# Transformer layers with softmax, gated linear and retention attention, and feed-forward blocks

A Trainium2 kernel in raw Bass, and a series of changes to it. Each change is traced through the code, then its result is given.

Python code appends instructions to five queues, `PE`, `V`, `A`, `G` and `SP`, and each signalling `op` returns a semaphore token that later operations can wait on. SP loads weight slabs into two `stage` buffers; `prepare` lets Activation write a rounded `hi` part and the Vector engine a `lo` remainder into a ring of slots, and `product` adds three matmuls per k tile into a PSUM bank. Banks 0 to 3 rotate through `next_bank`, banks 4 to 7 serve scores, transposes and reductions, and `free[b]` holds the token of the last user that the next writer must wait for. Attention runs as generators in `background`, stepped by `tick()` between the matmuls of the large products, while `after_ticks` and `owed` postpone short chains. `last_three` overlaps the end of a layer normalisation with the last weight pieces of one product and the first three of the next.

## The inputs

The reference program's inputs, by name, type and shape:

~~~text
x: float32 [1, 512, 1024]
norm1_g: float32 [1, 1024]
w_in: float32 [1, 1024, 6672]
moba_q_norm_g: float32 [1, 64]
moba_k_norm_g: float32 [1, 64]
t5_bias: float32 [32, 8]
gla_gate_up: float32 [1, 16, 512]
gla_gate_bias: float32 [1, 512]
gla_out_norm_g: float32 [1, 256]
w_branch_moba: float32 [1, 512, 1024]
w_branch_gla: float32 [1, 1024, 1024]
w_out: float32 [1, 1024, 1024]
norm2_g: float32 [1, 1024]
w_up: float32 [1, 1024, 4096]
w_down: float32 [1, 4096, 1024]
w_in_2: float32 [2, 1024, 3592]
w_out_2: float32 [2, 1024, 1024]
w_ff1_2: float32 [2, 1024, 4096]
w_ff2_2: float32 [2, 4096, 1024]
ln1_g_2: float32 [2, 1024]
ln1_b_2: float32 [2, 1024]
ln2_g_2: float32 [2, 1024]
ln2_b_2: float32 [2, 1024]
b_forget_2: float32 [2, 8]
ret_gn_g_2: float32 [2, 4, 128]
~~~

## The kernel

This version passes the check below. Parts that the changes do not touch are left out, as marked.

~~~python
from contextlib import ExitStack
import numpy as np
import concourse.bass as bass
from concourse import mybir
F32 = mybir.dt.float32
F32R = mybir.dt.float32r
BF16 = mybir.dt.bfloat16
U32 = mybir.dt.uint32
ALU = mybir.AluOpType
ACT = mybir.ActivationFunctionType
AX = mybir.AxisListType
KB = 1024
S = 512
NEG = -1.0e30
C_ID, C_BLK, C_GM, C_CM, C_COS, C_SIN, C_DEC, C_OH, C_END = 0, 128, 256, 384, 512, 1024, 1536, 3584, 4224
V_G1, V_G2, V_MQ, V_MK, V_GB, V_GO, V_LN1G, V_LN1B, V_LN2G, V_LN2B, V_RG, V_BF, V_T5, V_END = (
    0, 8, 16, 17, 18, 22, 24, 40, 56, 72, 88, 96, 98, 106)
def constants():
    c = np.zeros((128, C_END), np.float32)
    p = np.arange(128)
    c[:, C_ID:C_ID + 128] = np.eye(128)
    c[:, C_BLK:C_BLK + 128] = (p[:, None] // 64 == p[None, :] // 64) / 64.0
# ... lines 23 to 49 left out
    def __init__(self, handle):
        self.h, self.n = handle, 0
class Queue:
    def __init__(self, sem):
        self.sem, self.ops, self.seen = sem, [], {}
    def op(self, fn, *waits, sem=None, inc=1, signal=True):
        need = {}
        for s, v in flat(waits):
            if v > self.seen.get(s, 0):
                need[s] = max(need.get(s, 0), v)
        self.seen.update(need)
        s = (sem or self.sem) if signal else None
        if s:
            s.n += inc
        self.ops.append((list(need.items()), fn, s, inc))
        return (s, s.n) if s else None
# ... lines 66 to 72 left out
def build(nc, xT, w_in, gate_up, w_bm, w_bg, w_out, w_up, w_down, w_in2, w_out2, w_ff1, w_ff2,
          consts, params, out, vrev, cneg):
    ctx = ExitStack()
    with ctx:
        base = -(-nc.sbuf_base // 64) * 64
        def at(name, off_kb, shape, dt=F32):
            return nc.alloc_sbuf_tensor_at(name, shape, dt, offset=base + int(off_kb * KB))
        def sem(name):
            return Sem(ctx.enter_context(nc.semaphore(name)))
        PE, V, A, G, SP = (Queue(sem(n)) for n in ("s_pe", "s_dve", "s_act", "s_pool", "s_sp"))
# ... lines 83 to 107 left out
        H = at("H", g0 + 12, [128, 8, S])
# ... lines 109 to 112 left out
        banks = [ctx.enter_context(nc.psum_tensor(f"ps{i}", [128, 512], F32)) for i in range(8)]
        free = [None] * 8
        def done(*queues):
            return [(q.sem, q.sem.n) for q in queues]
# ... lines 117 to 133 left out
        def cols(src, c0, c1, k0=0, k1=8):
            for c in range(c0, c1, 256):
                slab(src, k0, k1, c, min(c + 256, c1), "T")
        def values(src, c0, c1):
            for c in range(c0, c1, 512):
                for k in (0, 4):
                    slab(src, k, k + 4, c, c + 512, "V")
# ... lines 141 to 160 left out
        for L in range(2):
# ... lines 162 to 173 left out
            for g in range(4):
                cols(w_ff1[L], 1024 * g, 1024 * g + 1024)
                cols(w_ff2[L], 0, 1024, 8 * g, 8 * g + 8)
        st_landed, st_free = {}, [None, None]
        w_tok, w_free, slot = {}, [None] * 7, {}
        state = {"slab": 0, "prep": 0, "use": 0, "bank": 0, "ahead": 3}
        ring_free = [0, 1, 2, 3]
        def load_slab():
            n = state["slab"]
            if n == len(slabs):
                return
            state["slab"] += 1
            for part, (v, nk, ncol, o) in enumerate(slabs[n]):
                if n == 0 and part:
                    t_x.append(load_x(0))
                dst = stage[n % 2][:, o:o + nk * ncol].rearrange("p (k c) -> p k c", k=nk)
                st_landed[n, part] = SP.op(lambda e, dst=dst, v=v: e.dma_start(dst, v), st_free[n % 2],
                                           sem=s_first if n == 0 and part else s_st[n % 2], inc=16)
            if n:
                for k in range(part):
                    st_landed[n, k] = st_landed[n, part]
        def widen(t):
            for u in (4, 5, 6):
                w_free[u] = t
                ring_free.append(u)
            state["ahead"] = 6
        def narrow():
            ring_free[:] = [u for u in ring_free if u < 4]
            state["ahead"] = 3
        def release(i, t):
            w_free[slot[i]] = t
            if slot[i] < 4 or state["ahead"] > 3:
                ring_free.append(slot[i])
        def prepare():
            i = state["prep"]
            if i == len(pieces) or not ring_free:
                return
            state["prep"] += 1
            u = slot[i] = ring_free.pop(0)
            n, part, (k0, k1, c0, c1), last = pieces[i]
            _, nk, ncol, o = slabs[n][part]
            src = stage[n % 2][:, o:o + nk * ncol].rearrange("p (k c) -> p k c", k=nk)[:, k0:k1, c0:c1]
            size = (k1 - k0) * (c1 - c0)
            m = c1 - c0
            if m <= 16:
                both = wh[u][:, 0:8 * (32 + m)].rearrange("p (k c) -> p k c", k=8)
                hi, lo = both[:, :, 0:m], both[:, :, 32:32 + m]
            else:
                hi, lo = (w[u][:, 0:size].rearrange("p (k c) -> p k c", k=k1 - k0) for w in (wh, wl))
            t_hi = A.op(lambda e: e.activation(hi, src, ACT.Copy), st_landed[n, part], w_free[u], sem=s_whi)
            t_lo = V.op(lambda e: e.tensor_tensor(lo, src, hi.bitcast(F32), ALU.subtract),
                          st_landed[n, part], t_hi, w_free[u], sem=s_wlo)
            if m <= 16:
                t_lo = [t_lo, V.op(lambda e: e.memset(both[:, :, m:32].bitcast(F32), 0.0), w_free[u], sem=s_wlo)]
            w_tok[i] = (both if m <= 16 else hi, lo, t_hi, t_lo)
            if last:
                st_free[n % 2] = [t_hi, t_lo]
                load_slab()
        def piece(ahead=None, more=0):
            i = state["use"]
            state["use"] += 1
            most = max(state["prep"] + 1 + (i + 1) % 2, i + 1) + more
            while state["prep"] < min(i + (ahead or state["ahead"]) + more, len(pieces), most) and ring_free:
                prepare()
            return i, w_tok[i]
        class Act:
            def __init__(self, hi, lo):
                self.hi, self.lo, self.t, self.free = hi, lo, [None] * 8, None
        P, Q = Act(Phi, Plo), Act(Qhi, Qlo)
        def product(o, w, k, c, x, kx, first, last, *waits, tok=slice(0, S), t_x=None):
            hi, lo, t_hi, t_lo = w
            PE.op(lambda e: e.matmul(o, hi[:, k, c], x.hi[:, kx, tok], start=first, stop=False),
                  t_hi, t_x or x.t[kx], list(waits), signal=False)
            PE.op(lambda e: e.matmul(o, hi[:, k, c], x.lo[:, kx, tok], start=False, stop=False), signal=False)
            return PE.op(lambda e: e.matmul(o, lo[:, k, c], x.hi[:, kx, tok], start=False, stop=last),
                         t_lo, sem=s_wpe, signal=last)
        def next_bank():
            b = state["bank"] % 4
            state["bank"] += 1
            return b
        def gemm(x, nk, evac, more=0):
            i, w = piece(more=more)
            width = w[0].shape[2]
            for c0 in range(0, width, 128):
                m = min(128, width - c0)
                b = next_bank()
                o = banks[b][0:m, :]
                for k in range(nk):
                    t = product(o, w, k, slice(c0, c0 + m), x, k, k == 0, k == nk - 1, free[b] if k == 0 else None)
                    tick()
                free[b] = evac(o, t)
            x.free = t
            release(i, t)
        def gemm_thin(x, dst, wait):
            i, (w, _, t_hi, t_lo) = piece()
            n, b = w.shape[2], next_bank()
            m = n - 32
            for k in range(8):
                for v in (x.hi, x.lo):
                    last = k == 7 and v is x.lo
                    t = PE.op(lambda e, k=k, v=v, last=last: e.matmul(
                        banks[b][0:n, :], w[:, k, :], v[:, k, :], start=(k == 0 and v is x.hi), stop=last),
                        t_hi, t_lo, x.t[k], free[b] if k == 0 else None, sem=s_wpe, signal=last)
                tick()
            x.free = t
# ... lines 279 to 282 left out
        def gemm_pair(x, evac0, evac1, order=range(8), between=None):
            two = [(piece(), next_bank()) for _ in range(2)]
            for n, k in enumerate(order):
                for (i, w), b in two:
                    t = product(banks[b][:, :], w, k, slice(0, 128), x, k, n == 0, n == 7, free[b] if n == 0 else None)
                    if n == 7:
                        release(i, t)
                        x.free = t
                        free[b] = t
                    tick()
            if between:
                between()
            for ((i, w), b), evac in zip(two, (evac0, evac1)):
                free[b] = evac(banks[b][:, :], free[b])
        def gemm_tok(x, evac):
            first = state["bank"]
            for q in range(4):
                i, (hi, lo, t_hi, t_lo) = piece()
                for n in range(4):
                    b = (first + n) % 4
# ... lines 303 to 311 left out
                        t = PE.op(lambda e, k=k, kk=kk, sl=sl, o=o, lo=lo: e.matmul(o, x.hi[:, kk, sl], lo[:, k, :],
                                                                                    start=False, stop=(kk == 7)),
                                  t_lo, sem=s_wpe, signal=(k == 1))
                        tick()
                    if q == 3:
                        free[b] = evac(n, banks[b][:, :], t)
                release(i, t)
                x.free = t
        background, pace = [], [0.0, 0.0]
        def step_background():
            while background:
                try:
                    next(background[0])
                    return
                except StopIteration:
                    background.pop(0)
        pending = []
        def after_ticks(n, f):
            pending.append([n, f])
        def tick():
# ... lines 332 to 336 left out
            pace[1] += pace[0]
            while pace[1] >= 1.0:
                pace[1] -= 1.0
                step_background()
        def later(*what):
            for f in what:
                for _ in range(3):
                    yield
                f()
# ... lines 346 to 350 left out
        def finish_background():
            while background:
                step_background()
# ... lines 354 to 366 left out
        def load_x(k):
            return SP.op(lambda e: e.dma_start(H[:, 2 * k:2 * k + 2, :], xv[:, 2 * k:2 * k + 2, :]),
                         sem=s_c[k], inc=16)
# ... lines 370 to 420 left out
        def first_scale():
            rms_scale(t_acc)
            for i in range(4):
                t_m = PE.op(lambda e, i=i: e.matmul(banks[5][:, i:i + 1], accq[:, 128 * i:128 * i + 128],
                                                    onec[:, 0:1], start=True, stop=True), t_acc)
            t = A.op(lambda e: e.activation(rcol[:, 4:8], banks[5][:, 0:4], ACT.Ln, bias=epsc), t_m)
            free[5] = t
            t_rtok.append(A.op(lambda e: e.activation(rtok, rcol[:, 4:8], ACT.Exp, scale=-0.5), t))
        Eb = [at(f"E{i}", g0 + 10 + 2 * i, [128, S]) for i in range(2)]
        val = [at(f"val{i}", g0 + 14 + 2 * i, [128, S]) for i in range(2)]
        def pair_ring(name, off):
            return [[at(f"{name}{what}{i}", off + 2 * n + 6 * i, [128, S], F32R)
                     for n, what in enumerate(("qs", "kh", "kl"))] for i in range(2)]
        ring = [pair_ring(f"m{p}", g0 + 18 + 12 * p) for p in range(2)]
        vv = at("vv", g0 + 42, [128, 4, 8, 128], F32R)
        pS = [at(f"pS{i}", g0 + 58 + 2 * i, [128, S]) for i in range(4)]
        PT = [at(f"PT{i}", g0 + 66 + 6.5 * i, [128, 13, 128], F32R) for i in range(2)]
        ym = at("ym", g0 + 84, [128, 4, S])
        gqk = at("gqk", 80, [128, 8, S])
        gv = at("gv", 96, [128, 4, 1024])
        nm, sm, ri = stat[:, 0:32], stat[:, 32:64], stat[:, 64:96]
        def t5_bias():
            rev = at("rev", g0 + 69, [128, 640])
            t = []
            for b, c in ((6, 0), (7, 320)):
                t_m = PE.op(lambda e, b=b, c=c: e.matmul(banks[b][:, 0:320], lhs[:, :], oh[:, c:c + 320], start=True,
                                                         stop=True), t_l, t_oh, free[b])
                t.append(V.op(lambda e, b=b, c=c: e.tensor_copy(rev[:, c:c + 320], banks[b][:, 0:320]), t_m))
                free[b] = t[-1]
            many = bass.AP(tensor=rev[:, :].tensor, offset=0, ap=[[640, 128], [0, 8], [1, 640]])
            return G.op(lambda e: e.dma_start(vrev.rearrange("h (a b) c -> (h a) b c", b=8), many), t, sem=s_c[8], inc=16)
        s_E = [sem(f"s_E{i}") for i in range(2)]
        t_E, E_free = {}, {}
        def load_E(h, *waits):
            src = bass.AP(tensor=vrev.tensor, offset=vrev.offset + 127 + h * 128 * 640, ap=[[639, 128], [1, S]])
            t_E[h] = G.op(lambda e: e.dma_start(Eb[h % 2][:, :], src), list(waits), sem=s_E[h % 2], inc=16)
        def to_sb(dst, t_r):
            def f(o, t, dst=dst):
                return V.op(lambda e: e.tensor_tensor(dst, o, rB[0:o.shape[0], :], ALU.mult), t, t_r)
            return f
        def hp(h):
            return slice(64 * (h % 2), 64 * (h % 2) + 64)
        s_dup = [[sem(f"s_dup{p}{i}") for i in range(2)] for p in range(2)]
        class Heads:
            def __init__(self, ring):
                self.ring, self.t, self.last_score = ring, {}, {}
            def ready(self, h):
                return h > 7 or len(self.t.get(h, ())) == 2
            def tiles(self, h):
                return self.ring[h // 2 % 2][h % 2]
# ... lines 471 to 476 left out
            def queries(self, j, src, t, sc, *waits):
                wait = [self.room(j), list(waits)]
                ts = []
                for h in (2 * j, 2 * j + 1):
                    qs, r, other = self.tiles(h)[0], hp(h), hp(h + 1)
                    hi, x = qs[r, :], src[r, :]
                    t1 = A.op(lambda e, hi=hi, x=x: e.activation(hi, x, ACT.Copy, scale=sc), t, wait)
                    t2 = V.op(lambda e, hi=hi, x=x, qs=qs, other=other: e.scalar_tensor_tensor(
                        out=qs[other, :], in0=x, scalar=sc, in1=hi.bitcast(F32), op0=ALU.mult, op1=ALU.subtract), t1, t)
# ... lines 486 to 502 left out
        val_free = [None, None]
        owed = []
        def settle():
            while owed:
                owed.pop(0)()
        def qk_square(heads, m, t_in):
            v, s = val[m % 2], sq[m % 2]
            t = A.op(lambda e: e.activation(s[:, :], v[:, :], ACT.Square), t_in, sq_free[m % 2])
            after_ticks(7, lambda: qk_mean(heads, m, t))
        def qk_mean(heads, m, t):
            s = sq[m % 2]
            if m < 2:
                settle()
            b = 7 if m < 2 else next_bank()
            t = PE.op(lambda e: e.matmul(banks[b][:, :], blk, s[:, :], start=True, stop=True), t, free[b], t_const)
            sq_free[m % 2] = free[b] = t
            owed.append(lambda: qk_scale(heads, m, t, b))
            after_ticks(2, settle)
        def qk_scale(heads, m, t, b):
            j, v, s = m // 2, val[m % 2], sq[m % 2]
            t = A.op(lambda e: e.activation(tB[:, :], banks[b][:, :], ACT.Ln, bias=epsc), t, rb_free[0])
            free[b] = t
            t = A.op(lambda e: e.activation(s[:, :], tB[:, :], ACT.Exp, scale=-0.5), t)
            rb_free[0] = t
            gain = prm[:, V_MK:V_MK + 1] if m % 2 else mqs
            t = V.op(lambda e: e.scalar_tensor_tensor(out=v[:, :], in0=v[:, :], scalar=gain, in1=s[:, :],
                                                      op0=ALU.mult, op1=ALU.mult), t)
            sq_free[m % 2] = t
            if m % 2:
                val_free[1] = heads.keys(j, v, t, t_xread)
            else:
                val_free[0] = heads.queries(j, v, t, 1.0, t_xread)
        def softmax_heads(heads, vv, t_v, bias_of, finished):
            t_max, t_exp, t_ri, t_pt, t_norm, biases = {}, {}, {}, {}, {}, {}
            hi_T, lo_T = PT
            def bias_for(n):
                if n < 32:
                    biases[n] = bias_of(n // 4, n % 4)
            def scores(n):
                if n >= 32:
                    return
                h, i = n // 4, n % 4
                w, sb, p, c = 128 * (i + 1), 4 + n % 2, pS[n % len(pS)], n
                bias, t_b = biases[n]
                qs, kh, kl = heads.tiles(h)
                q = qs[:, 128 * i:128 * i + 128]
# ... lines 549 to 557 left out
            def exponentials(n):
                if n >= 32:
                    return
                w, p, c = 128 * (n % 4 + 1), pS[n % len(pS)], n
                t_exp[n] = A.op(lambda e: e.activation(p[:, 0:w], p[:, 0:w], ACT.Exp, bias=nm[:, c:c + 1], scale=-1.0,
                                                       accum_out=sm[:, c:c + 1]), t_max[n])
            def reciprocals(n):
                if 0 <= n < 32:
                    t_ri[n] = V.op(lambda e: e.reciprocal(ri[:, n:n + 1], sm[:, n:n + 1]), t_exp[n])
            def normalise(n):
                if 0 <= n < 32:
                    w, p = 128 * (n % 4 + 1), pS[n % len(pS)]
                    t_norm[n] = A.op(lambda e: e.activation(p[:, 0:w], p[:, 0:w], ACT.Copy, scale=ri[:, n:n + 1]), t_ri[n])
            def turn(n):
                h, i = n // 4, n % 4
                w, p = 128 * (i + 1), pS[n % len(pS)]
                t = t_norm[n]
                for j in range(i + 1):
                    t2 = PE.op(lambda e, j=j: e.transpose(banks[6][:, 128 * j:128 * j + 128],
                                                          p[:, 128 * j:128 * j + 128], ident), t, free[6])
                pS_free[n % len(pS)] = t2
                hi, lo = (x[:, i:4 * i + 1:3, :] for x in (hi_T, lo_T))
                src = banks[6][:, 0:w].rearrange("p (j q) -> p j q", j=i + 1)
                t = A.op(lambda e: e.activation(hi, src, ACT.Copy), t2, PT_free[0])
                t2 = V.op(lambda e: e.tensor_tensor(lo, src, hi.bitcast(F32), ALU.subtract), t, t2)
                free[6] = [t, t2]
                t_pt.setdefault(h, []).append([t, t2])
            def weigh(h):
                o = banks[7][:, :]
                for j in range(4):
                    for x in (hi_T, lo_T):
                        last = j == 3 and x is lo_T
                        t = PE.op(lambda e, j=j, x=x, last=last: e.matmul(
                            o[:, 128 * j:S], vv[:, j, h, :], x[:, 4 * j:3 * j + 4, :].rearrange("p b c -> p (b c)"),
                            start=(j == 0 and x is hi_T), stop=last), t_pt[h], t_v, free[7], signal=last)
                PT_free[0] = free[7] = t
                def end():
                    free[7] = finished(h, o, t)
                owed.append(end)
            bias_for(0)
            bias_for(1)
            for n in range(-3, 32):
                while not heads.ready((n + 3) // 4):
                    yield
                normalise(n + 1)
                settle()
                scores(n + 3)
                bias_for(n + 5)
                yield
                settle()
                if n >= 4 and n % 4 == 0:
                    weigh(n // 4 - 1)
                if n >= 0:
                    turn(n)
                exponentials(n + 3)
                reciprocals(n + 2)
                yield
            settle()
            yield
            weigh(7)
            yield
            settle()
        def split_values(vv, b, o, t, sc, *waits):
            o8 = o.rearrange("p (h d) -> p h d", h=8)
            hi, lo = vv[:, b, :, 0:64], vv[:, b, :, 64:128]
            t1 = A.op(lambda e: e.activation(hi, o8, ACT.Copy, scale=sc), t, list(waits))
            t2 = V.op(lambda e: e.scalar_tensor_tensor(out=lo, in0=o8, scalar=sc, in1=hi.bitcast(F32),
                                                       op0=ALU.mult, op1=ALU.subtract), t1, t)
            return [t1, t2]
        def both_halves(dst, o, t, *waits):
            t1 = A.op(lambda e: e.activation(dst, o[64:128, :], ACT.Copy), t, list(waits))
            return V.op(lambda e: e.tensor_tensor(dst, o[0:64, :], dst, ALU.add), t1, t)
        pS_free, PT_free = [None] * 4, [None]
        t_mv = [None] * 4
        bias_done = {}
        bias_read = [None, None]
        moba = Heads(ring)
        def ev_val(m):
            def ev(o, t):
                t1 = V.op(lambda e: e.tensor_tensor(val[m % 2][:, :], o, rB[:, :], ALU.mult),
                          t, t_rB, t_xread, val_free[m % 2])
                after_ticks(2, lambda: qk_square(moba, m, t1))
                return t1
            return ev
        gemm_pair(P, ev_val(0), ev_val(1), between=first_scale)
        def first_biases():
            t_vrev = t5_bias()
            PT_free[0] = [t_vrev, c8, t_maskf]
            load_E(0, t_vrev, t_xread, t_rB, t_rtok)
            load_E(1)
        after_ticks(4, first_biases)
        def ev_mv(b, o, t):
            t_mv[b] = split_values(vv, b, o, t, rtok[:, b:b + 1], t_rtok)
            return t_mv[b]
        gemm_tok(P, ev_mv)
        ym_t = [None] * 4
        def moba_done(h, o, t):
            ym_t[h // 2] = both_halves(ym[hp(h), h // 2, :], o, t)
            return ym_t[h // 2]
        def moba_bias(h, i):
            if i == 1 and 1 <= h < 7:
                load_E(h + 1, bias_done[4 * h - 1])
            return Eb[h % 2][:, 128 * (3 - i):S], t_E[h]
        background.append(softmax_heads(moba, vv, t_mv, moba_bias, moba_done))
# ... lines 662 to 665 left out
        def ev_gqk(j):
            def ev(o, t):
                t_gqk[j] = to_sb(gqk[:, j, :], t_rB)(o, t)
                return t_gqk[j]
            return ev
        for ev in (ev_val(2), ev_val(3), ev_gqk(0), ev_gqk(1), ev_val(4), ev_val(5), ev_gqk(2), ev_gqk(3),
                   ev_gqk(4), ev_val(6), ev_val(7), ev_gqk(5), ev_gqk(6), ev_gqk(7)):
# ... lines 673 to 675 left out
            def ev_gv(b, o, t, half=half):
                t_gv.append(V.op(lambda e: e.tensor_scalar(gv[:, b, 512 * half:512 * half + 512], o, rtok[:, b:b + 1],
                                                           None, ALU.mult), t, t_rtok))
                return t_gv[-1]
# ... lines 680 to 694 left out
        AT = at("AT", g0 + 10, [128, 4, 128])
# ... lines 696 to 698 left out
        t_on = [None] * 4
        def log_sigmoid(z, bias, n, t, w_a, w_b, dst_a, dst_b):
            t1 = A.op(lambda e: e.activation(dst_a, z, ACT.Abs, bias=bias), t, w_a)
            t1 = A.op(lambda e: e.activation(dst_a, dst_a, ACT.Exp, scale=-1.0), t1)
# ... lines 703 to 706 left out
        def gla():
            last = [tg0, tg1]
            for hd in range(4):
# ... lines 710 to 766 left out
                for vh in range(2):
                    b = 6 + vh
                    if vh:
                        yield
                    for i in range(4):
                        PE.op(lambda e, i=i, b=b, vh=vh, hd=hd: e.matmul(
                            banks[b][:, 128 * i:128 * i + 128],
                            gv[:, i, 256 * hd + 128 * vh:256 * hd + 128 * vh + 128], AT[:, i, :],
                            start=(i == 0), stop=False, skip_group_check=True), t_at, t_gv, free[b], signal=False)
                    for n in range(1, 8):
                        t = PE.op(lambda e, n=n, b=b, vh=vh, qd=qd: e.matmul(
                            banks[b][:, 64 * n:64 * n + 64], Sst[:, n, 128 * vh:128 * vh + 128],
                            qd[:, 64 * n:64 * n + 64], start=False, stop=(n == 7), skip_group_check=True), t_s)
                    o = on[:, 2 * hd + vh, :]
                    t_o = V.op(lambda e, b=b, o=o: e.tensor_copy(o, banks[b][:, :]), t, t_moba)
                    free[b] = t_o
                    t_l = t
                    last = [t_l, t_o]
                    tt = A.op(lambda e, o=o, vh=vh: e.activation(sq[vh][:, :], o, ACT.Square), t_o, sq_free[vh])
                    t_sq.append(tt)
                yield
                yield
                t = V.op(lambda e: e.tensor_tensor(sq[0][:, :], sq[0][:, :], sq[1][:, :], ALU.add), t_sq)
                sq_free[1] = t
                yield
                sq_free[0] = tp = PE.op(lambda e: e.matmul(banks[5][:, :], onev[:, :], sq[0][:, :], start=True,
                                                           stop=True), t, free[5], t_const)
                t = A.op(lambda e: e.activation(tB[:, :], banks[5][:, :], ACT.Ln, bias=epsc), tp, rb_free[0])
                free[5] = t
                t = A.op(lambda e: e.activation(tm1[:, :], tB[:, :], ACT.Exp, scale=-0.5), t, last)
                rb_free[0] = t
                for vh in range(2):
                    o = on[:, 2 * hd + vh, :]
                    t2 = V.op(lambda e, o=o, vh=vh: e.scalar_tensor_tensor(
                        out=o, in0=o, scalar=prm[:, V_GO + vh:V_GO + vh + 1], in1=tm1[:, :],
                        op0=ALU.mult, op1=ALU.mult), t)
                t_on[hd] = t2
                last = [last, t2, t_s, t_at]
                yield
        background.append(gla())
        pace[0] = 0.70
        t_go, t_gm = [None] * 8, [None] * 8
        for j in range(8):
            def ev(o, t, j=j):
                t_go[j] = V.op(lambda e: e.tensor_tensor(go[:, j, :], o, rB[:, :], ALU.mult), t, t_rB, t_moba)
                return t_go[j]
            gemm(P, 8, ev)
        for j in range(8):
            def ev(o, t, j=j):
                t_gm[j] = V.op(lambda e: e.tensor_tensor(gm[:, j, :], o, rB[:, :], ALU.mult), t, t_rB, t_moba)
                return t_gm[j]
            gemm(P, 8, ev)
# ... lines 819 to 828 left out
        def sigmoid_of(x, j, ts):
            ts[j] = A.op(lambda e: e.activation(x[:, j, :], x[:, j, :], ACT.Sigmoid), ts[j])
# ... lines 831 to 836 left out
        for j in range(8):
            def ev(o, t, j=j):
                t_gg[j] = V.op(lambda e: e.tensor_tensor(gh[:, j, :], o, rB[:, :], ALU.mult), t, t_gla)
                return t_gg[j]
# ... lines 841 to 856 left out
        for j in range(8):
            def ev(o, t, j=j):
                t1 = V.op(lambda e: e.tensor_tensor(gh[:, j, :], o, gh[:, j, :], ALU.mult), t, t_gg[j])
                t2 = V.op(lambda e: e.tensor_tensor(gh[:, j, :], gh[:, j, :], gm[:, j, :], ALU.add), t1, t_gm[j])
# ... lines 861 to 866 left out
        for j in range(8):
            def ev(o, t, j=j):
                t_h[j] = V.op(lambda e: e.tensor_tensor(H[:, j, :], o, xr[:, j, :], ALU.add), t, t_x, Q.t[j])
                return t_h[j]
# ... lines 871 to 881 left out
        def hidden(scale_tok=None):
            t_start = done(PE, V, A)
            rl_free, f_free = [t_start, t_start], [t_start, t_start]
            def up(j, o, t):
                r, f = rl[j % 2], fq2[j % 2]
                if scale_tok is None:
                    t_r = A.op(lambda e: e.activation(r[:, :], o, ACT.Relu), t, rl_free[j % 2])
                else:
                    t_r = V.op(lambda e: e.scalar_tensor_tensor(out=r[:, :], in0=o, scalar=0.0, in1=rB[:, :],
                                                                op0=ALU.max, op1=ALU.mult),
                               t, scale_tok, rl_free[j % 2])
                t = A.op(lambda e: e.activation(f[:, :], r[:, :], ACT.Square), t_r, f_free[j % 2])
                rl_free[j % 2] = t
                f_free[j % 2] = split(Q, j, f[:, :], t)
                return t_r
            return up
        def ff(up, first, begun, whole):
            for g in range(4):
                for j in range(begun if g == 0 else 0, 8):
                    gemm(P, 8, lambda o, t, j=j: up(j, o, t))
                for j in range(whole if g == 3 else 8):
                    def ev(o, t, j=j, g=g):
                        if first and g == 0:
                            t_h[j] = V.op(lambda e: e.scalar_tensor_tensor(
                                out=H[:, j, :], in0=H[:, j, :], scalar=first, in1=o, op0=ALU.mult, op1=ALU.add),
                                t, t_h[j])
                        else:
                            t_h[j] = V.op(lambda e: e.tensor_tensor(H[:, j, :], H[:, j, :], o, ALU.add), t, t_h[j])
                        return t_h[j]
                    if g == 3 and j == 0 and whole == 6:
                        narrow()
                    gemm(Q, 8, ev, more=int(g == 3 and whole == 5 and j == 4))
                    if g == 3:
                        yield j
        up1 = hidden(t_rB)
        widen(done(PE, V, A))
        gemm_pair(P, lambda o, t: up1(0, o, t), lambda o, t: up1(1, o, t), between=lambda: rms_scale(t_acc, done(V)))
        for j in ff(up1, None, 2, 6):
            split(P, j, H[:, j, :], t_h[j])
        for j in (6, 7):
            def ev(o, t, j=j):
                t_h[j] = V.op(lambda e: e.tensor_tensor(H[:, j, :], H[:, j, :], o, ALU.add), t, t_h[j])
                return t_h[j]
            gemm(Q, 8, ev)
            split(P, j, H[:, j, :], t_h[j])
        alpha = float(4 ** 0.25)
# ... lines 928 to 938 left out
            def tile(self, j):
                if j == 0:
                    self.acc = V.op(lambda e: e.tensor_copy(accq[:, :], H[:, 0, :]), t_h[0], self.start)
                else:
                    self.acc = V.op(lambda e: e.tensor_tensor(accq[:, :], accq[:, :], H[:, j, :], ALU.add),
                                    t_h[j], self.acc)
                if j == 1:
                    background.append(spaced([self.centre], 3))
                    pace[0] = 1.0
                for k in {2: (0,), 3: (1, 2), 4: (3, 4)}.get(j, ()):
                    self.deviate(k, slice(0, S))
# ... lines 950 to 978 left out
        class Half:
            def __init__(self, norm, sl, vg, vb, keep):
                self.n, self.sl, self.vg, self.vb, self.keep = norm, sl, vg, vb, keep
                self.y, self.fin, self.sub = {}, {}, {}
# ... lines 983 to 989 left out
            def minus(self, *ks):
                sl = self.sl
                for k in ks:
                    self.y[k] = V.op(lambda e, k=k: e.tensor_tensor(d8[:, k, sl], H[:, k, sl], muB[:, sl], ALU.subtract),
                                     self.t_m, t_h[k], self.n.d[k])
            def scale(self):
                sl, n = self.sl, self.n
                t = PE.op(lambda e: e.matmul(banks[5][:, sl], onec[:, :], acc2[:, sl], start=True, stop=True),
                          n.acc2, free[5])
                t = V.op(lambda e: e.tensor_tensor(qB[:, sl], banks[5][:, sl], qB[:, sl], ALU.subtract), t, self.q)
                free[5] = t
                t = A.op(lambda e: e.activation(tB[:, sl], qB[:, sl], ACT.Ln, bias=eps5), t, rb_free[0])
                self.r = A.op(lambda e: e.activation(rB[:, sl], tB[:, sl], ACT.Exp, scale=-0.5), t, n.start)
            def times(self, *ks):
                sl = self.sl
                for k in ks:
                    t = V.op(lambda e, k=k: e.tensor_tensor(d8[:, k, sl], d8[:, k, sl], rB[:, sl], ALU.mult),
                             self.r, self.y[k])
                    g, b = (prm[:, v + k:v + k + 1] for v in (self.vg, self.vb))
                    self.fin[k] = A.op(lambda e, k=k, g=g, b=b: e.activation(H[:, k, sl], d8[:, k, sl], ACT.Identity,
                                                                             bias=b, scale=g), t)
                    if self.keep:
                        self.sub[k] = A.op(lambda e, k=k: e.activation(P.hi[:, k, sl], H[:, k, sl], ACT.Copy),
                                           self.fin[k], P.free)
            def lows(self, *ks):
                sl = self.sl
                for k in ks if self.keep else ():
                    t = V.op(lambda e, k=k: e.tensor_tensor(P.lo[:, k, sl], H[:, k, sl], P.hi[:, k, sl].bitcast(F32),
                                                            ALU.subtract), self.sub[k])
                    self.sub[k] = [self.sub[k], t]
        def last_three(norm, scale, vg, vb, nxt, out_half=None, last_wide=False):
# ... lines 1021 to 1023 left out
            A_, B_ = (Half(norm, sl, vg, vb, nxt is not None) for sl in halves)
            def part(p, hf, ks, then=True):
                sl, (i, w), b = halves[hf], tail[p], (low, high)[hf][p]
                for k in ks:
# ... lines 1028 to 1062 left out
            for k in range(2, 5):
                A_.times(k)
                A_.lows(k - 1)
            part(2, 1, range(8))
            norm.add()
            if nxt:
                two = [(piece(1), next_bank()) for _ in range(3)]
            def head(half, ks):
                for k in ks if nxt else ():
                    for (i, w), b in two:
                        t = product(banks[b][:, half.sl], w, k, slice(0, 128), P, k, k == 0, k == 7, free[b],
                                    tok=half.sl, t_x=half.sub[k])
                        if k == 7 and half is B_:
                            P.free = t
                            release(i, t)
                return t if nxt else None
            head(A_, (0, 1, 2))
            B_.mean()
            A_.times(5)
            A_.lows(4)
            B_.minus(0, 1)
            head(A_, (3, 4))
            B_.scale()
            A_.times(6)
            A_.lows(5)
            B_.minus(2, 3, 4)
            A_.times(7)
            A_.lows(6, 7)
            if nxt:
                prepare()
            head(A_, (5, 6, 7))
            if not nxt:
                out_half(0, A_.fin)
            B_.minus(5, 6, 7)
            B_.times(0)
            for k in range(1, 8):
                B_.times(k)
                B_.lows(k - 1)
                if nxt is None:
                    out_half(1, B_.fin, k)
            B_.lows(7)
            if nxt:
                prepare()
            for k in range(8):
                t_h[k] = [A_.fin[k], B_.fin[k]]
                P.t[k] = [A_.sub.get(k), B_.sub.get(k)]
            rb_free[0] = B_.r
            sq_free[:] = [norm.acc2, norm.acc2]
            if nxt:
                t = head(B_, range(8))
                for (_, b), ev in zip(two, nxt):
                    free[b] = ev(banks[b][:, :], t)
        fring = [pair_ring("f0", g0 + 54), pair_ring("f1", g0 + 28)]
        fvv = at("x_fvv", g0 + 66, [128, 4, 8, 128], F32R)
        pS = [at(f"x_pS{i}", g0 + 12 + 2 * i, [128, S]) for i in range(2)] + [rB, tB]
        PT = [at(f"x_PT{i}", g0 + 40 + 6.5 * i, [128, 13, 128], F32R) for i in range(2)]
        Cb = [at(f"x_Cb{i}", g0 + 16 + 2 * i, [128, S]) for i in range(2)]
# ... lines 1120 to 1129 left out
        IT = at(f"x_IT", g0 + 36, [128, 4, S])
# ... lines 1131 to 1136 left out
        def decay(h):
            return dec[:, h - 1, :] if h else accq[:, :]
        for L in range(2):
# ... lines 1140 to 1143 left out
            def ev_fq(j):
                return lambda o, t: fox.queries(j, o, t, 0.125, t_ph)
            def ev_fk(j):
                return lambda o, t: fox.keys(j, o, t, t_ph)
# ... lines 1148 to 1169 left out
            def ev_fv(b, o, t):
                t_fv[b] = split_values(fvv, b, o, t, 1.0, t_ph)
                return t_fv[b]
# ... lines 1173 to 1218 left out
            def rdst(j):
                return rqk[:, j, :] if j < 6 else rqk2[:, j - 6, :]
            def ev_r(j):
                def ev(o, t):
                    sc = 1.0 if j < 4 else float(128 ** -0.5)
                    t1 = V.op(lambda e: e.scalar_tensor_tensor(out=rdst(j), in0=o, scalar=sc, in1=tab[:, 0, :],
# ... lines 1225 to 1304 left out
            for j in range(4):
                def ev(o, t, j=j):
                    t_rg[j] = A.op(lambda e: e.activation(rg[:, j, :], o, ACT.Copy), t, t_fox)
                    return t_rg[j]
# ... lines 1309 to 1319 left out
            A.op(lambda e: e.preload_act_table_set("natural_log_exp_and_others"), signal=False)
            def ev_out(j):
                def ev(o, t):
                    t_h[j] = V.op(lambda e: e.scalar_tensor_tensor(out=H[:, j, :], in0=H[:, j, :], scalar=alpha, in1=o,
                                                                   op0=ALU.mult, op1=ALU.add), t, t_h[j])
                    return t_h[j]
                return ev
            widen(done(PE, V, A))
            gemm_pair(Q, ev_out(0), ev_out(1))
            sq_free[:] = [done(PE, V), done(PE, V)]
            norm = Norm()
            norm.tile(0)
            norm.tile(1)
            for j in range(2, 5):
                gemm(Q, 8, ev_out(j), more=int(j == 4))
                norm.tile(j)
            up = hidden()
            last_three(norm, alpha, V_LN1G + 8 * L, V_LN1B + 8 * L,
                       [lambda o, t, j=j: up(j, o, t) for j in range(3)])
            norm = None
            for j in ff(up, alpha, 3, 5):
                if norm is None:
                    sq_free[:] = [done(PE, V), done(PE, V)]
                    norm = Norm()
                norm.tile(j)
        s_out = sem("s_out")
        ov = out.rearrange("(k p) t -> p k t", p=128)
        def out_half(hf, fin, k=None):
            ks = (0, 4) if k is None else (k - 1,) if k % 2 else ()
            n = 4 if k is None else 2
            for k0 in ks:
                SP.op(lambda e, k0=k0: e.dma_start(ov[:, k0:k0 + n, halves[hf]], H[:, k0:k0 + n, halves[hf]]),
                      [fin[j] for j in range(k0, k0 + n)], sem=s_out, inc=16)
        last_three(norm, None, V_LN2G + 8, V_LN2B + 8, None, out_half)
        assert state["use"] == len(pieces)
        block = ctx.enter_context(nc.Block())
        @block.sync
        def _(e):
            SP.run(e)
            e.wait_ge(s_out.h, s_out.n)
        @block.gpsimd
        def _(e):
            G.run(e)
        @block.scalar
        def _(e):
            A.run(e)
        @block.vector
        def _(e):
            V.run(e)
        @block.tensor
        def _(e):
            PE.run(e)
def kernel(**inputs):
# ... lines 1373 to 1377 left out
    def column(v):
        return v.reshape(-1, 128).T
# ... lines 1380 to 1401 left out
    args = {k: nc.dram_tensor(k, v.shape, _mybir.dt.from_np(v.dtype), kind="ExternalInput").ap()
            for k, v in arrays.items()}
    out = nc.dram_tensor("out_T", (1024, 512), _mybir.dt.float32, kind="ExternalOutput").ap()
    vrev = nc.dram_tensor("vrev", (8, 128, 640), _mybir.dt.float32, kind="Internal").ap()
    cneg = nc.dram_tensor("cneg", (2, 8, 512), _mybir.dt.float32, kind="Internal").ap()
# ... lines 1407 to 1412 left out
~~~

## The check

Each version is built for the chip and then run in the instruction-level simulator with its race detector on. The run must end, and the outputs must be finite and agree with the reference within bounds. A version can fail by a data race (a PSUM bank conflict among them), a semaphore race, a deadlock, NaN or inf, wrong values, a read of memory that it has not written, or a refusal by the build. The simulator fills memory that was never written with NaN and refuses most reads of bytes that still belong to an earlier tile.

## Change 1, to the kernel above

~~~diff
--- before.py
+++ after.py
@@ -189,9 +189,6 @@
                 dst = stage[n % 2][:, o:o + nk * ncol].rearrange("p (k c) -> p k c", k=nk)
                 st_landed[n, part] = SP.op(lambda e, dst=dst, v=v: e.dma_start(dst, v), st_free[n % 2],
                                            sem=s_first if n == 0 and part else s_st[n % 2], inc=16)
-            if n:
-                for k in range(part):
-                    st_landed[n, k] = st_landed[n, part]
         def widen(t):
             for u in (4, 5, 6):
                 w_free[u] = t
@@ -229,11 +226,11 @@
             if last:
                 st_free[n % 2] = [t_hi, t_lo]
                 load_slab()
-        def piece(ahead=None, more=0):
+        def piece(ahead=None):
             i = state["use"]
             state["use"] += 1
-            most = max(state["prep"] + 1 + (i + 1) % 2, i + 1) + more
-            while state["prep"] < min(i + (ahead or state["ahead"]) + more, len(pieces), most) and ring_free:
+            most = max(state["prep"] + 1 + (i + 1) % 2, i + 1)
+            while state["prep"] < min(i + (ahead or state["ahead"]), len(pieces), most) and ring_free:
                 prepare()
             return i, w_tok[i]
         class Act:
@@ -251,8 +248,8 @@
             b = state["bank"] % 4
             state["bank"] += 1
             return b
-        def gemm(x, nk, evac, more=0):
-            i, w = piece(more=more)
+        def gemm(x, nk, evac):
+            i, w = piece()
             width = w[0].shape[2]
             for c0 in range(0, width, 128):
                 m = min(128, width - c0)
@@ -910,7 +907,9 @@
                         return t_h[j]
                     if g == 3 and j == 0 and whole == 6:
                         narrow()
-                    gemm(Q, 8, ev, more=int(g == 3 and whole == 5 and j == 4))
+                    if g == 3 and whole == 5 and j == 4:
+                        prepare()
+                    gemm(Q, 8, ev)
                     if g == 3:
                         yield j
         up1 = hidden(t_rB)
@@ -1331,7 +1330,9 @@
             norm.tile(0)
             norm.tile(1)
             for j in range(2, 5):
-                gemm(Q, 8, ev_out(j), more=int(j == 4))
+                if j == 4:
+                    prepare()
+                gemm(Q, 8, ev_out(j))
                 norm.tile(j)
             up = hidden()
             last_three(norm, alpha, V_LN1G + 8 * L, V_LN1B + 8 * L,
~~~

The change drops the loop that makes every part of a slab wait for its last DMA, and replaces the `more` argument by `prepare()` calls before two `gemm` calls. Two things are to be checked: whether each part's own count on `s_st[n % 2]` proves that part landed, and whether each explicit `prepare()` finds a slot in `ring_free` and leaves `piece()` the lookahead that `last_three` needs.

For `n > 0`, `load_slab` issues one SP DMA per part of a slab. All of them add 16 to `s_st[n % 2]` and wait only for `st_free[n % 2]`, so a second part is in flight together with the first. With the semaphore at c, two parts get the tokens c + 16 and c + 32, and `prepare` hands c + 16 to the `activation(hi, src, ACT.Copy)` of the first. The Trainium skill's page "DMA: Bandwidth & Descriptors" says that a transfer's engines finish independently, and that a later DMA on the same semaphore can fill an earlier one's count. Fifteen increments of the first part and one of the second also make c + 16, so Activation may read bytes that have not landed.

At both `prepare()` calls `ahead` is 6 and the ring has seven slots. The previous `piece()` stopped at i + 5, so at most five are held and two are free. `piece()` still fills piece i itself, since `most` is at least `i + 1`. That place holds; the wait on `s_st[n % 2]` has two possible producers.

Verdict: it fails with a semaphore race.

Result: the version failed with a semaphore race.

~~~text
SemaphoreRace: Activation (I-1254) waits for semaphore $106 s_stage1 >= 32, which can be met by SP (I-192) (incremented it to 32) and also by SP (I-193) (incremented it to 48): on hardware the wait may pass after either.
~~~

## Change 2, to the kernel above

~~~diff
--- before.py
+++ after.py
@@ -1081,16 +1081,14 @@
             A_.times(5)
             A_.lows(4)
             B_.minus(0, 1)
-            head(A_, (3, 4))
+            head(A_, (2, 3))
             B_.scale()
             A_.times(6)
             A_.lows(5)
             B_.minus(2, 3, 4)
             A_.times(7)
             A_.lows(6, 7)
-            if nxt:
-                prepare()
-            head(A_, (5, 6, 7))
+            head(A_, (4, 5, 6, 7))
             if not nxt:
                 out_half(0, A_.fin)
             B_.minus(5, 6, 7)
@@ -1102,6 +1100,7 @@
                     out_half(1, B_.fin, k)
             B_.lows(7)
             if nxt:
+                prepare()
                 prepare()
             for k in range(8):
                 t_h[k] = [A_.fin[k], B_.fin[k]]
~~~

The change alters the `k` lists of the second and third `head(A_, ...)` calls in `last_three` and moves the first `prepare()` beside the second, after `B_.lows(7)`. Two things are to be checked: whether the `head(A_, ...)` calls together add each `k` exactly once to every bank, and whether both later `prepare()` calls still find `ring_free` slots and fill pieces before `gemm` takes them.

`two` holds three pieces with three banks, and `head` issues one `product` per bank for every k in its list, with `first` given as `k == 0`. For `A_` the lists are now (0, 1, 2), (2, 3) and (4, 5, 6, 7). That is 3 + 2 + 4 = 9 products per bank for 8 values of k, and k = 2 stands twice. A matmul with `start=False` adds where an earlier matmul has set the bit, and k = 0 has written those columns. Each of the three banks therefore holds its sum plus a second k = 2 term over `A_`'s tokens. The operands wait on `half.sub[k]`, so nothing races.

Both `prepare()` calls return when `not ring_free` or when no piece is left, and otherwise fill the next piece in order. A later `piece()` fills a missing one, because `most` is at least `i + 1` and `head(B_, range(8))` has called `release` for its three pieces by then. That place holds.

The extra term passes through `up` for j = 0, 1 and 2, is rectified and squared, and reaches `H` through `Q`, so the values are wrong.

Verdict: it gives wrong values.

Result: the version gave wrong values.

~~~text
output 0 (1, 512, 1024): relative error 2.582e-02 (under 2e-2 is asked for); farthest at (0, 28, 880): 0.13478267192840576 for 0.3283137083053589
~~~

## Change 3, to the kernel above

~~~diff
--- before.py
+++ after.py
@@ -441,6 +441,9 @@
         nm, sm, ri = stat[:, 0:32], stat[:, 32:64], stat[:, 64:96]
         def t5_bias():
             rev = at("rev", g0 + 69, [128, 640])
+            lhs = at("t5col", g0 + 72, [33, 128])
+            t5 = bass.AP(tensor=prm[:, :].tensor, offset=V_T5, ap=[[V_END, 33], [1, 8], [0, 16]])
+            t_l = V.op(lambda e: e.tensor_copy(lhs[:, :].rearrange("p (h c) -> p h c", h=8), t5), t_prm)
             t = []
             for b, c in ((6, 0), (7, 320)):
                 t_m = PE.op(lambda e, b=b, c=c: e.matmul(banks[b][:, 0:320], lhs[:, :], oh[:, c:c + 320], start=True,
@@ -510,18 +513,16 @@
             t = A.op(lambda e: e.activation(s[:, :], v[:, :], ACT.Square), t_in, sq_free[m % 2])
             after_ticks(7, lambda: qk_mean(heads, m, t))
         def qk_mean(heads, m, t):
+            settle()
             s = sq[m % 2]
-            if m < 2:
-                settle()
-            b = 7 if m < 2 else next_bank()
-            t = PE.op(lambda e: e.matmul(banks[b][:, :], blk, s[:, :], start=True, stop=True), t, free[b], t_const)
-            sq_free[m % 2] = free[b] = t
-            owed.append(lambda: qk_scale(heads, m, t, b))
+            t = PE.op(lambda e: e.matmul(banks[7][:, :], blk, s[:, :], start=True, stop=True), t, free[7], t_const)
+            sq_free[m % 2] = free[7] = t
+            owed.append(lambda: qk_scale(heads, m, t))
             after_ticks(2, settle)
-        def qk_scale(heads, m, t, b):
+        def qk_scale(heads, m, t):
             j, v, s = m // 2, val[m % 2], sq[m % 2]
-            t = A.op(lambda e: e.activation(tB[:, :], banks[b][:, :], ACT.Ln, bias=epsc), t, rb_free[0])
-            free[b] = t
+            t = A.op(lambda e: e.activation(tB[:, :], banks[7][:, :], ACT.Ln, bias=epsc), t, rb_free[0])
+            free[7] = t
             t = A.op(lambda e: e.activation(s[:, :], tB[:, :], ACT.Exp, scale=-0.5), t)
             rb_free[0] = t
             gain = prm[:, V_MK:V_MK + 1] if m % 2 else mqs
@@ -640,12 +641,10 @@
                 return t1
             return ev
         gemm_pair(P, ev_val(0), ev_val(1), between=first_scale)
-        def first_biases():
-            t_vrev = t5_bias()
-            PT_free[0] = [t_vrev, c8, t_maskf]
-            load_E(0, t_vrev, t_xread, t_rB, t_rtok)
-            load_E(1)
-        after_ticks(4, first_biases)
+        t_vrev = t5_bias()
+        PT_free[0] = [t_vrev, c8, t_maskf]
+        load_E(0, t_vrev, t_xread, t_rB, t_rtok)
+        load_E(1)
         def ev_mv(b, o, t):
             t_mv[b] = split_values(vv, b, o, t, rtok[:, b:b + 1], t_rtok)
             return t_mv[b]
~~~

The change builds `lhs` inside `t5_bias` at `g0 + 72`, calls `t5_bias` and the first `load_E` calls immediately, and puts every `qk_mean` in `banks[7]` after `settle()`. Two things are to be checked: whether `t5col` occupies bytes no other live tile holds until its matmuls finish, and whether `free[7]` names the last reader whenever `t5_bias`, `qk_mean` or `weigh` writes `banks[7]`.

`t5col` is [33, 128] in F32, 512 bytes a partition, from g0 + 72 to g0 + 72.5 KB. `rev` takes 2560 bytes from g0 + 69 and ends at g0 + 71.5. `PT[0]` spans g0 + 66 to g0 + 72.5, so it covers both, and `PT[1]` begins where `t5col` ends. No other printed tile in use at that time reaches those bytes. The matmuls wait for `t_l`, the copies into `rev` for the matmuls, and the DMA behind `t_vrev` for both copies. `PT_free[0]` contains `t_vrev`, and the first write of `hi_T` in `turn` waits for it, so `lhs` has been read by then.

`t5_bias` stores its copy out of bank 7 in `free[7]`, on which the first `qk_mean` waits. Every `qk_mean` runs `settle()` directly before its matmul, so an owed `Ln` or `end` is issued first and sets `free[7]` to its reader. In the loop `settle()` stands before `weigh` with no `yield` between. Only `weigh(7)` has one, and `ready(7)` has by then required the queries and keys that `qk_scale` issues for m = 6 and 7, so no `qk_mean` is left.

Verdict: it passes the check.

Result: the version passed the check.
